# A change to a kernel

A Trainium2 kernel in Tile. Each change is traced through the code before it is run; then its result is given, and at the end why.

## The inputs

From the reference program:

~~~python
D_MODEL = 1024
BATCH = 1
SEQ = 1024
DEPTH = 2
PLE_DIM = 256
N_EVEN = (DEPTH + 1) // 2
N_ODD = DEPTH // 2
A_WIDTH = D_MODEL // 2
A_GROUPS = 4
A_GROUP_DIM = A_WIDTH // A_GROUPS
A_CHUNK = 128
B_HEADS = 4
B_HEAD_DIM = (D_MODEL // 2) // B_HEADS
B_WIDTH = B_HEADS * B_HEAD_DIM
B_CONV = 4
B_CHUNK = 64
C_HEADS = 8
C_HEAD_DIM = D_MODEL // (2 * C_HEADS)
C_VALUE_DIM = 2 * C_HEAD_DIM
Q_BLOCK = 128
D_FF = 4 * D_MODEL
EVEN_IN = 2 * A_WIDTH + 4 * B_WIDTH + 2 * B_HEADS
NORM_EPS = 1e-6
RES_SCALE = 0.5
kernel_name = 'hybrid_gmlp_gdn_diffattn_trunk'
_drawn_inputs = setup_inputs
def setup_inputs(seed: int = 0) -> dict:
    key = jax.random.key(seed)
    ks = jax.random.split(key, 32)
    f32 = jnp.float32
    def normal(k, shape, scale):
        return jax.random.normal(k, shape, f32) * scale
    def gain(k, shape):
        return 1.0 + 0.1 * jax.random.normal(k, shape, f32)
    dt = jnp.exp(jax.random.uniform(ks[9], (N_EVEN, B_HEADS), f32,
                                    minval=math.log(1e-3), maxval=math.log(1e-1)))
    return {
        'x': normal(ks[0], (BATCH, SEQ, D_MODEL), 1.0),
        'p': normal(ks[1], (DEPTH, BATCH, SEQ, PLE_DIM), 1.0),
        'ln_mix_e': gain(ks[2], (N_EVEN, D_MODEL)),
        'w_in_e': normal(ks[3], (N_EVEN, D_MODEL, EVEN_IN), D_MODEL ** -0.5),
        'gmlp_v_gain': gain(ks[4], (N_EVEN, A_WIDTH)),
        'gmlp_ws': normal(ks[5], (N_EVEN, A_GROUPS, A_CHUNK, A_CHUNK), A_CHUNK ** -0.5),
        'gmlp_bs': gain(ks[6], (N_EVEN, A_GROUPS, A_CHUNK)),
        'gdn_conv': normal(ks[7], (N_EVEN, B_CONV, 3 * B_WIDTH), B_CONV ** -0.5),
        'gdn_a_log': jnp.log(jax.random.uniform(ks[8], (N_EVEN, B_HEADS), f32, minval=1.0, maxval=16.0)),
        'gdn_dt_bias': dt + jnp.log(-jnp.expm1(-dt)),
        'gdn_out_gain': gain(ks[10], (N_EVEN, B_HEAD_DIM)),
        'w_out_e': normal(ks[11], (N_EVEN, A_WIDTH + B_WIDTH, D_MODEL), (A_WIDTH + B_WIDTH) ** -0.5 * RES_SCALE),
        'ln_mix_o': gain(ks[12], (N_ODD, D_MODEL)),
        'w_qkv_o': normal(ks[13], (N_ODD, D_MODEL, 3 * C_HEADS * C_VALUE_DIM), D_MODEL ** -0.5),
        'attn_q_gain': gain(ks[14], (N_ODD, C_HEAD_DIM)),
        'attn_k_gain': gain(ks[15], (N_ODD, C_HEAD_DIM)),
        'diff_lambda': normal(ks[16], (N_ODD, 4, C_HEAD_DIM), 0.1),
        'attn_sub_gain': gain(ks[17], (N_ODD, C_VALUE_DIM)),
        'w_out_o': normal(ks[18], (N_ODD, C_HEADS * C_VALUE_DIM, D_MODEL), (C_HEADS * C_VALUE_DIM) ** -0.5 * RES_SCALE),
        'ln_mlp': gain(ks[19], (DEPTH, D_MODEL)),
        'w_mlp1': normal(ks[20], (DEPTH, D_MODEL, D_FF), D_MODEL ** -0.5),
        'w_mlp2': normal(ks[21], (DEPTH, D_FF, D_MODEL), D_FF ** -0.5 * RES_SCALE),
        'ln_ple': gain(ks[22], (DEPTH, D_MODEL)),
        'w_ple_gate': normal(ks[23], (DEPTH, D_MODEL, D_MODEL), D_MODEL ** -0.5),
        'w_ple_proj': normal(ks[24], (DEPTH, PLE_DIM, D_MODEL), PLE_DIM ** -0.5 * RES_SCALE),
    }
def setup_inputs(seed=0):
    import zlib
    import numpy as np
    out = dict(_drawn_inputs(seed))
    spreads = {}
    factors = {'gmlp_v_gain': 3.496,
     'attn_q_gain': 3.067,
     'attn_k_gain': 3.262,
     'ln_ple': 5.002,
     'diff_lambda': 3.143}
    for name, (base, spread) in spreads.items():
        noise = np.random.default_rng([zlib.crc32(name.encode()), seed]).standard_normal(out[name].shape)
        drawn = base * np.exp(spread * noise) if base else spread * noise
        out[name] = __import__('jax').numpy.asarray(drawn.astype(out[name].dtype))
    for name, factor in factors.items():
        out[name] = (out[name] * factor).astype(out[name].dtype)
    return out
~~~

## The kernel

This version passes the check below. Parts that the changes do not touch are left out, as marked.

~~~python
import contextlib
import functools
import itertools
import math
from contextlib import ExitStack
import concourse.bass as bass
import concourse.tile as tile
from concourse import mybir
from concourse.masks import make_identity
F32 = mybir.dt.float32
F32R = mybir.dt.float32r
AF = mybir.ActivationFunctionType
# ... lines 13 to 18 left out
S = 1024
# ... lines 20 to 26 left out
WB = 12
# ... lines 28 to 35 left out
def f32(ap):
    return ap.bitcast(F32)
class Ordered:
# ... lines 39 to 43 left out
        self.lag, self.last, self.before = lag, None, [None] * lag
        self.floor = None
    def slot(self):
        self.before.append(self.last)
    def behind(self, inst, mark):
        self.tc.add_manual_dep(inst.ins, mark, mybir.DependencyInfo(mybir.DependencyClass.NoSync, mybir.DependencyReason.DATA), reason="order of issue")
    def _next(self, inst):
        self.mark = inst.ins.name
        if self.floor:
            self.behind(inst, self.floor)
        if not self.lag:
            return
        if not self.fill:
            self.last = inst.ins
        elif self.before[-self.lag] is not None:
            self.behind(inst, self.before[-self.lag].name)
# ... lines 60 to 63 left out
class Weight:
    def __init__(self, T, srcs, nk, m, lo_engine=None, per=2, raws=None):
        self.T, self.srcs, self.nk, self.m, self.per, self.raws = T, srcs, nk, m, per, raws or []
        self.lo_engine = lo_engine or T.nc.vector
        self.tiles = []
        self.pieces = -(-nk // per)
    def split(self, upto=None):
        while len(self.tiles) < min(upto or self.pieces, self.pieces):
            if len(self.raws) == len(self.tiles):
                self.load()
            self.tiles.append(self.T.parts(self.raws[len(self.tiles)], self.lo_engine))
    def load(self):
# ... lines 76 to 79 left out
        self.raws.append(raw)
    def at(self, k, cols=slice(None)):
        return [x[:, k % self.per, cols] for x in self.tiles[k // self.per]]
class Proj:
    def __init__(self, label, srcs, m, units, n, lo_engine=None):
        self.label, self.srcs, self.m, self.units, self.n, self.lo_engine = label, srcs, m, units, n, lo_engine
class Trunk:
    def __init__(self, tc, ctx):
# ... lines 88 to 90 left out
        self.wp = ctx.enter_context(tc.tile_pool(name="w", bufs=2))
        self.hp = ctx.enter_context(tc.tile_pool(name="hs", bufs=1))
        self.tp = ctx.enter_context(tc.tile_pool(name="tmp", bufs=TB))
        self.sp = ctx.enter_context(tc.tile_pool(name="small", bufs=2))
        self.rp = ctx.enter_context(tc.tile_pool(name="region", bufs=1))
# ... lines 96 to 101 left out
        make_identity(nc, self.ident)
        self.identr = self.cp.tile([P, P], F32R, name="identr")
        nc.vector.tensor_copy(self.identr, self.ident)
        self.ones = self.cp.tile([P, 1], F32, name="ones")
        nc.vector.memset(self.ones, 1.0)
        self.mhalf = self.cp.tile([P, 8], F32, name="mhalf")
        nc.vector.memset(self.mhalf, -0.5)
        warm = self.cp.tile([P, 1], F32, name="warm")
        nc.scalar.activation(warm, self.ones, AF.Tanh)
        self.hs = [None, None]
    def nm(self, s):
        self.n += 1
        return f"{s}_{self.n}"
    def tmp(self, cols=HT):
        t = self.tp.tile([P, HT], F32, tag="t", name=self.nm("t"))
        return t if cols == HT else t[:, :cols]
    def slot(self, tag, shape, dt=F32, name="s"):
        return self.rp.tile(shape, dt, tag=tag, name=self.nm(name))
    def aux(self, shape, tag, name):
        return self.ps.tile(shape, F32, tag=tag, name=self.nm(name))
    def mm_ps(self):
        self.turn += 1
        return self.aux([P, HT], self.wide[self.turn % len(self.wide)], "mm")
    def aux_ps(self):
        return self.aux([P, HT], "aux", "aux")
    def raw(self, n, m):
        return self.wp.tile([P, n, m], F32, tag="raw", name=self.nm("raw"), bufs=RB)
    def parts(self, raw, lo_engine):
        hi, lo = (self.wp.tile(list(raw.shape), F32R, tag="w", name=self.nm("w"), bufs=WB) for _ in range(2))
        return self.split(raw, hi, lo, lo_engine)
    def weight(self, ap, nk, m, lo_engine=None, per=2):
        w = Weight(self, [(ap, 0)], nk, m, lo_engine, per)
        w.split()
        return w
    def stream(self, projs, first=None):
        def load(j):
            if j < len(projs):
                return Weight(self, projs[j].srcs, KT, projs[j].m, projs[j].lo_engine)
        nxt, later = first or load(0), []
        nxt.split()
        for j, cur in enumerate(projs):
            w, nxt = nxt, load(j + 1)
            while first and j == 0 and len(nxt.raws) < nxt.pieces:
                nxt.load()
            for u, after in enumerate(cur.units(w)):
                for f in later:
                    f()
                later = [after] if after else []
                if nxt:
                    nxt.split(min(4, u * 4 // cur.n + 1))
                elif u >= cur.n - 1:
                    while later:
                        later.pop()()
                yield
    def mm3(self, ps, a, b, first, last, more=False):
        mm = functools.partial(self.pe.matmul, skip_group_check=more)
        mm(ps, lhsT=a[0], rhs=b[0], start=first, stop=False)
        mm(ps, lhsT=a[0], rhs=b[1], start=False, stop=False)
        mm(ps, lhsT=a[1], rhs=b[0], start=False, stop=last)
    def new_hs(self):
        self.hs_new = [[None] * KT, [None] * KT]
        self.sqs = [None, None]
        self.r, self.rb = [None, None], [None, None]
    def hs_parts(self, half, k):
# ... lines 166 to 172 stand in the diff
        hi, lo = self.hs_parts(half, k)
        nc.scalar.activation(hi, h, AF.Copy, scale=gain)
        nc.vector.scalar_tensor_tensor(lo, h, gain, f32(hi), ALU.mult, ALU.subtract)
        self.hs_new[half][k] = (hi, lo)
    def add_square(self, half, h):
        nc = self.nc
        if self.sqs[half] is None:
            self.sqs[half] = self.sp.tile([P, HT], F32, tag=f"sqs{half}", name=self.nm("sqs"), bufs=1)
            nc.scalar.activation(self.sqs[half], h, AF.Square)
        else:
            sq = self.tmp()
            nc.scalar.activation(sq, h, AF.Square)
            nc.vector.tensor_tensor(self.sqs[half], self.sqs[half], sq, ALU.add)
    def take_hs(self, half, ms=None, rows=True):
        self.r[half], self.rb[half] = self.rms(half, self.sqs[half], ms, rows)
        self.hs[half] = self.hs_new[half]
    def rms(self, half, sqs, ms=None, rows=True):
        nc = self.nc
        if ms is None:
            pt = self.aux_ps()
            for t in range(4):
                self.pe.matmul(pt[:, t : t + 1], lhsT=sqs[:, t * P : (t + 1) * P], rhs=self.ones[:, 0:1], start=True, stop=True)
            ms = self.sp.tile([P, 4], F32, tag="ms", name=self.nm("ms"))
            nc.vector.tensor_scalar(ms, pt[:, 0:4], 1.0 / D, EPS, ALU.mult, ALU.add)
        r = self.sp.tile([P, 4], F32, tag=f"r{half}", name=self.nm("r"))
        nc.gpsimd.tensor_tensor(r, ms, self.mhalf[:, 0:4], ALU.pow)
        rb = None
        if rows:
            pb = self.aux_ps()
            for t in range(4):
                self.pe.matmul(pb[:, t * P : (t + 1) * P], lhsT=r[:, t : t + 1].to_broadcast([P, P]), rhs=self.ident, start=True, stop=True)
            rb = self.sp.tile([P, HT], F32, tag=f"rb{half}", name=self.nm("rb"), bufs=1)
            nc.scalar.copy(rb, pb)
        return r, rb
    def mlp(self, x, x_tags, gain, w1, w2, gain_next, h_dram, p, last):
        nc = self.nc
        NCH = 8
        x11, x21, x12, x22 = x[0][0:4], x[0][4:], x[1][0:4], x[1][4:]
        b11, b21 = self.hs_new[0][0:4], self.hs_new[0][4:]
        def tt(out, a, b, op):
            nc.vector.tensor_tensor(out, a, b, op)
            return out
        def large(tags):
            hi, lo = (self.slot(t, [P, 4, HT], F32R, "t") for t in tags)
            return [(hi[:, k], lo[:, k]) for k in range(4)]
        def operands():
            t3 = []
            for k in range(4):
                for m in (k, 4 + k):
                    self.normed(x[1][m], m, 1, gain)
                tt(x12[k], x22[k], x12[k], ALU.subtract)
                t3.append(self.split(x12[k], *self.hs_parts(1, k)))
            t2 = large(("A4", "A5"))
            for k in range(4):
                tt(x11[k], x12[k], x11[k], ALU.add)
                self.split(x11[k], *t2[k])
            t1s = []
            def make_t4():
# ... lines 231 to 237 stand in the diff
                return [self.split(t1s[k], *t) for k, t in enumerate(large((x_tags[0][1], x_tags[1][1])))]
            return t3, t2, make_t4, make_t1
        gd = [[self.dp.tile([2, P, HT], F32, name=self.nm("gd")) for _ in range(NCH)] for _ in range(7)]
        us, g11s, marks = {}, {}, []
        def load(out, src):
            self.pe.behind(nc.sync.dma_start(out, src), marks[-AHEAD])
        def block(c, r, k):
            out = []
            for i in range(2):
                out.append(self.raw(2, 256))
                r0, c0 = (4 * k + 2 * i) * P, c * 512 + r * 256
                nc.sync.dma_start(out[i], w1[r0 : r0 + 2 * P, c0 : c0 + 256].rearrange("(k p) m -> p k m", p=P))
            return out
        def product(raws, b, ps=None):
            a = [self.parts(raw, nc.vector) for raw in raws]
            new = not ps
            ps = ps or [self.mm_ps() for _ in range(2)]
            for i in range(2):
                for k in range(4):
                    self.mm3(ps[i], [y[:, k % 2, i * P : (i + 1) * P] for y in a[k // 2]], b[k], new and k == 0, k == 3, not new)
                marks.append(self.pe.mark)
            return ps
        def tiles(tags, name):
            return [self.slot(t, [P, HT], F32, name) for t in tags]
        def relu2(g, src):
            nc.scalar.activation(g, src, AF.Relu)
            nc.scalar.activation(g, g, AF.Square)
        def save(n, c, g):
            for i in range(2):
                nc.sync.dma_start(gd[n - 1][c][i], g[i])
        def places(c):
            o = 2 * (c % 2)
            us[c], g11s[c] = tiles((f"c{o}", f"c{o + 1}"), "u"), tiles((f"c{4 + o}", f"c{5 + o}"), "g")
            return us[c], g11s[c]
        def front(c, away=None):
            u, g11 = (tiles(("c8", "c9"), "u"), tiles(("c10", "c11"), "g")) if away else places(c)
            ps = product(block(c, 0, 0), b11)
            for i in range(2):
                nc.scalar.copy(u[i], ps[i])
            product(block(c, 0, 1), b21, ps)
            for i in range(2):
                relu2(g11[i], ps[i])
            for i, t in enumerate((*u, *g11) if away else ()):
                nc.sync.dma_start(away[i], t)
        def rest(c):
            u, g11 = us.pop(c), g11s.pop(c)
            g12, g21, g22 = (tiles((f"c{8 + 2 * i}", f"c{9 + 2 * i}"), "g") for i in range(3))
            v, g2 = ([self.sp.tile([P, HT], F32, tag=f"{n}{h}", name=self.nm("v"), bufs=1) for n in ("sqs", "rb")] for h in range(2))
            s1 = self.slot("B", [P, 2, 2, 256], F32, "s1")
            s1 = [s1[:, i] for i in range(2)]
            a21, a22, a11 = block(c, 1, 0), block(c, 1, 1), block(c, 0, 0)
            for i in range(2):
                tt(s1[i], a21[i], a22[i], ALU.add)
                tt(a21[i], a11[i], a21[i], ALU.subtract)
                tt(a11[i], s1[i], a11[i], ALU.subtract)
            ps = product(a21, t3)
            for i in range(2):
                nc.scalar.copy(v[i], ps[i])
            ps6 = product(a11, t2)
            if not t4:
                t4.extend(make_t4())
            for i in range(2):
                tt(u[i], u[i], ps6[i], ALU.add)
                tt(v[i], u[i], v[i], ALU.add)
            product(a22, t4, ps)
            for i in range(2):
                tt(g21[i], u[i], ps[i], ALU.add)
                relu2(g21[i], g21[i])
                tt(g11[i], g21[i], g11[i], ALU.subtract)
            save(3, c, g21)
            save(7, c, g11)
            if not t1:
                t1.extend(make_t1())
            ps = product(s1, t1)
            for i in range(2):
                tt(g22[i], v[i], ps[i], ALU.add)
# ... lines 314 to 316 left out
            for i in range(2):
                tt(a12[i], a12[i], a11[i], ALU.subtract)
            product(a12, b22, ps)
            for i in range(2):
                tt(g12[i], u[i], ps[i], ALU.add)
                relu2(g12[i], g12[i])
            save(1, c, g12)
            for i in range(2):
                tt(g2[i], g11[i], g12[i], ALU.add)
            save(6, c, g2)
            for i in range(2):
                tt(g22[i], g22[i], g2[i], ALU.subtract)
                tt(g21[i], g21[i], g2[i], ALU.subtract)
# ... lines 330 to 358 left out
        def kept(half, k):
            return self.hp.tile([P, 1, HT], F32, tag=f"{('hi', 'lo')[k % 2]}{half}{k // 2}", name=self.nm("keep"))
# ... lines 361 to 364 left out
        def left(n, kt):
# ... lines 366 to 370 left out
            if n == 6:
                s1 = keep[1, kt] = load2(kept(0, kt), 1, 0, kt)
                s2 = load2(raw(), 1, 1, kt)
                tt(s1, s1, s2, ALU.add)
                return tt(s2, s1, keep[0, kt], ALU.subtract)
            if n == 5:
                return keep[1, kt]
            if n == 3:
                s4 = load2(raw(), 0, 1, kt)
                tt(s4, s4, keep[0, kt], ALU.add)
                return tt(s4, s4, keep[1, kt], ALU.subtract)
            if n == 7:
                s3 = load2(raw(), 1, 0, kt)
                return tt(s3, keep[0, kt], s3, ALU.subtract)
            return load2(raw(), int(n == 4), 1, kt)
        def product2(n, ps=None, beside={}):
            new = not ps
            ps = ps or [self.mm_ps() for _ in range(4)]
            for kt in range(NK):
# ... lines 390 to 402 left out
                marks.append(self.pe.mark)
# ... lines 404 to 410 left out
        for q in range(4):
            nc.scalar.copy(u[q], ps[q])
            tt(acc[q][1], acc[q][1], ps[q], ALU.add)
        ps = product2(6)
        for q in range(4):
            tt(u[q], u[q], ps[q], ALU.add)
        ps = product2(5, beside={4: (0, 4), 8: (0, 0), 12: (1, 4)})
        for q in range(4):
            tt(acc[4 + q][0], acc[4 + q][0], ps[q], ALU.add)
        for q in range(4):
            for m, h in ((q, 0), (4 + q, 0), (4 + q, 1)):
                tt(acc[m][h], acc[m][h], u[q], ALU.add)
        product2(3, ps)
        for q in range(4):
            tt(acc[q][0], acc[q][0], ps[q], ALU.add)
            put(q, 0)
        ps = product2(7)
        for q in range(4):
            tt(acc[4 + q][0], acc[4 + q][0], ps[q], ALU.add)
            put(4 + q, 0)
        product2(4, ps)
        for q in range(4):
            tt(acc[4 + q][1], acc[4 + q][1], ps[q], ALU.add)
# ... lines 434 to 436 left out
        for q in range(4):
            tt(acc[q][1], acc[q][1], ps[q], ALU.add)
# ... lines 439 to 444 left out
    def split_p(self, p):
        nc = self.nc
        hi = self.slot("A4", [P, 2, S], F32R, "phi")
        lo = self.slot("A5", [P, 2, S], F32R, "plo")
        src = p.rearrange("(t p) f -> p t f", p=P)
        for i in range(4):
            raw = self.tmp().rearrange("p (t f) -> p t f", t=2)
            nc.sync.dma_start(raw, src[:, 2 * i : 2 * i + 2])
# ... lines 453 to 457 left out
            self.split(ps, hi[:, :, cs], lo[:, :, cs])
        return [[[x[:, k, h * HT : (h + 1) * HT] for x in (hi, lo)] for k in range(2)] for h in range(2)]
    def weight_p(self, wpj, j):
        nc = self.nc
        raw = self.tmp().rearrange("p (k m) -> p k m", k=2)
        nc.sync.dma_start(raw, wpj[:, j * 256 : (j + 1) * 256].rearrange("(k p) m -> p k m", p=P))
        hi = self.slot(f"c{2 * j}", [P, 2, 256], F32R, "wph")
        nc.scalar.copy(hi, raw)
        lo = self.slot(f"c{2 * j + 1}", [P, 2, 256], F32R, "wpl")
        nc.vector.tensor_tensor(lo, raw, f32(hi), ALU.subtract)
        return hi, lo
    def ple(self, pT, acc, wg, wpj, gain_next, h_dram):
        nc = self.nc
        gates = []
        def close():
# ... lines 473 to 476 left out
            t = self.tmp()
            nc.vector.tensor_tensor(t, ps, rb[h], ALU.mult)
            nc.scalar.activation(t, t, AF.Tanh, scale=0.5)
            t2 = self.tmp()
# ... lines 481 to 486 left out
        for h in range(2):
            for j in range(4):
                w = self.weight(wg[:, j * 256 : (j + 1) * 256], KT, 256)
                for ml in range(2):
# ... lines 491 to 501 left out
                    gates.append((h, m, ps))
# ... lines 503 to 506 left out
    def ple_out(self, pT, acc, gain, wg, wpj, out):
# ... lines 508 to 513 left out
        def tt(out, a, b, op):
            nc.vector.tensor_tensor(out, a, b, op)
            return out
# ... lines 517 to 523 left out
        def right(n, make):
            b = []
            for k in R:
                src = make(k)
                if n % 2:
                    hi, lo = (self.slot(f"c{2 * k + i}", [P, HT], F32R, "w") for i in range(2))
                else:
                    hi, lo = (self.wp.tile([P, 1, HT], F32R, tag="w", name=self.nm("w"), bufs=WB)[:, 0] for _ in range(2))
                b.append(self.split(src, hi, lo))
            return b
        def left(half, k0, make):
            return [self.split(make(k), *self.hs_parts(half, k0 + k)) for k in R]
        def weight_p(l):
            ws = []
            for k in range(2):
                t = self.raw(1, HT)
                nc.sync.dma_start(t[:, 0], wpj[k * P : (k + 1) * P, l * HT : (l + 1) * HT])
                if k:
                    hi, lo = (self.slot(f"c{12 + i}", [P, HT], F32R, "wp") for i in range(2))
                else:
                    both = self.slot("B", [P, 2, HT], F32R, "wp")
                    hi, lo = both[:, 0], both[:, 1]
                ws.append(self.split(t[:, 0], hi, lo))
# ... lines 547 to 565 left out
        def gate(i, q, ps, plus, cols=slice(0, HT)):
            y = self.tmp()
            if plus is not None:
                tt(y[:, cols], plus[:, cols], ps[:, cols], ALU.add)
# ... lines 570 to 583 left out
        u.append(self.sp.tile([P, HT], F32, tag="sqs0", name=self.nm("u"), bufs=1))
# ... lines 585 to 588 left out
        u.append(self.sp.tile([P, HT], F32, tag="sqs1", name=self.nm("u"), bufs=1))
        nc.scalar.copy(u[3], pss[3])
        t2 = [self.slot(f"c{8 + k}", [P, HT], F32, "t2") for k in R]
        for k in R:
            b = raw(0, 1, k)
            tt(b, b, raw(0, 0, k), ALU.subtract)
            tt(t2[k], b, raw(1, 1, k), ALU.subtract)
        def make_t4(k):
            b = raw(1, 0, k)
            return tt(b, b, t2[k], ALU.add)
# ... lines 599 to 602 left out
        s1, s2 = ([self.hp.tile([P, HT], F32, tag=f"{n}1{k}", name=self.nm("s")) for k in R] for n in ("hi", "lo"))
        for k in R:
            z = self.tmp()
            nc.scalar.activation(z, acc[k][1], AF.Copy, scale=gain[:, k : k + 1])
            scaled(s1[k], 4 + k, 1, z, ALU.add)
            scaled(s2[k], k, 0, s1[k], ALU.subtract)
# ... lines 609 to 611 left out
        for q in R:
            ps = product(q, a22, t4s)
            w.append(self.slot(f"c{8 + q}", [P, HT], F32, "w"))
            nc.scalar.copy(w[q], ps)
        def make_t3(k):
            b = raw(1, 1, k)
            return tt(b, b, raw(0, 1, k), ALU.subtract)
        def make_s3(k):
            z = self.tmp()
            nc.scalar.activation(z, acc[k][1], AF.Copy, scale=gain[:, k : k + 1])
            return scaled(z, k, 0, z, ALU.subtract)
        t3s = right(4, make_t3)
        s3s = left(0, 4, make_s3)
        for q in R:
            ps = product(q, s2s, t2s)
            tt(u[q], u[q], ps, ALU.add)
        s1s = left(0, 0, lambda k: s1[k])
        v = [self.hp.tile([P, HT], F32, tag=f"hi1{k}", name=self.nm("v")) for k in R]
        def make_t1(k):
            b = raw(0, 1, k)
            return tt(b, b, raw(0, 0, k), ALU.subtract)
        t1s = right(5, make_t1)
        for q in R:
            ps = product(q, s3s, t3s)
            tt(v[q], u[q], ps, ALU.add)
# ... lines 637 to 641 left out
        for q in R:
            pss.append(product(q, s1s, t1s))
# ... lines 644 to 655 left out
    def load_x(self, rows, half, gain, h_dram):
# ... lines 657 to 659 left out
        def keep(k, ps):
            xt = self.slot(f"c{k % 4}", [P, HT], F32, "xt")
            (nc.vector.tensor_copy if k % 4 else nc.scalar.copy)(xt, ps)
            nc.sync.dma_start(h_dram[k, :, half * HT : (half + 1) * HT], xt)
        def squares(i, u):
            for t in (2 * u, 2 * u + 1):
                inst = nc.scalar.activation(junk[:, t % 2], rows[t][:, i * HT : (i + 1) * HT], AF.Square, accum_out=ss[:, i, t : t + 1])
                if not half:
                    self.pe.behind(inst, marks[3 + 4 * i])
        late, marks = [], []
        for k in range(KT):
            ps = self.aux([P, HT], "aux" if half else ("aux", "tr", "sc")[k % 3], "aux")
            for t in range(4):
                self.pe.transpose(ps[:, t * P : (t + 1) * P], rows[t][:, k * P : (k + 1) * P], self.ident)
            marks.append(self.pe.mark)
            self.put_h(k, half, ps, gain[:, k : k + 1])
            late.append((k, ps))
            if half:
# ... lines 678 to 683 left out
        with contextlib.nullcontext() if half else self.tc.high_priority(EARLY):
            for i in range(0 if half else 4):
# ... lines 686 to 689 left out
            self.take_hs(half, ms)
# ... lines 691 to 693 left out
    def attn_consts(self, q_gain, k_gain, lam, sub_gain, lam_init):
# ... lines 695 to 704 left out
        lp = self.tmp(256)
# ... lines 706 to 714 left out
        nc.vector.tensor_tensor(nl, e[:, 1:2], e[:, 0:1], ALU.subtract)
        nc.vector.tensor_scalar(nl, nl, -lam_init, None, ALU.add)
        self.qg, self.kg, self.sg, self.nlam = qg, kg, sg, nl
    def attention(self, w_qkv, w_out, gain_next, h_dram):
# ... lines 719 to 746 left out
        def proj_qk(hd, qk):
            def evac(t2, ps):
                if not qk:
                    qk.append([self.slot(f"c{2 * (hd % 2) + i}", [P, 4, P], F32, "q") for i in range(2)])
                    qk.append([self.slot(f"c{4 + i}", [P, 4, P], F32, "k") for i in range(2)])
                sq = self.tmp()
# ... lines 753 to 766 left out
        def proj_v(pr, hf, out):
            def evac(t2, ps):
                if len(out) == pr:
                    out.append(self.slot(f"A{pr % 2}", [P, NT, 256], F32, "v"))
# ... lines 771 to 774 left out
        half = (slice(0, 64), slice(64, P))
# ... lines 776 to 784 left out
        def begin(hd):
            qk = qks[hd]
            ks = self.slot(f"A{2 + hd % 2}", [P, 2, S], F32R, "ks")
            def put_k(hf):
# ... lines 789 to 791 left out
                for r in range(2):
                    own, other = half[r], half[1 - r]
                    dst = ks[:, r, hf * HT : (hf + 1) * HT]
                    nc.scalar.activation(dst[own], pt[own], AF.Copy, scale=self.kg[own])
                    nc.vector.scalar_tensor_tensor(dst[other], pt[own], self.kg[own], f32(dst[own]), ALU.mult, ALU.subtract)
            def put_q(b2):
# ... lines 798 to 802 left out
                for r in range(2):
                    own, other = half[r], half[1 - r]
                    nc.scalar.activation(qh[own, r], pt[own, 0 : 2 * P], AF.Copy, scale=self.qg[own])
                    nc.vector.tensor_copy(qh[other, r], f32(qh[own, r]))
                    nc.vector.scalar_tensor_tensor(ql[own, r], pt[own, 0 : 2 * P], self.qg[own], f32(qh[own, r]), ALU.mult, ALU.subtract)
# ... lines 808 to 810 left out
        class Block:
# ... lines 812 to 821 left out
            def logits(me, r):
# ... lines 823 to 829 left out
                for c in range(nch):
                    k0, k1 = c * HT, min(n, (c + 1) * HT)
                    ps = self.aux([P, HT], next(qk_tag), "qk")
                    self.pe.matmul(ps[:, : k1 - k0], lhsT=qh[:, r, qs], rhs=ks[:, r, k0:k1], start=True, stop=False)
                    self.pe.matmul(ps[:, : k1 - k0], lhsT=ql[:, r, qs], rhs=ks[:, r, k0:k1], start=False, stop=True)
                    nc.vector.tensor_tensor_reduce(
                        out=lg[:, k0:k1], in0=ps[:, : k1 - k0], in1=al[:, u0 + k0 : u0 + k1], scale=-1.0,
# ... lines 837 to 844 left out
            def transpose(me):
                me.aT = []
                for c in range((me.n + HT - 1) // HT):
                    k0, k1 = 4 * c, min(me.b + 1, 4 * c + 4)
                    pt = self.aux([P, HT], "tr", "tr")
                    for k in range(k0, k1):
                        self.pe.transpose(pt[:, (k - k0) * P : (k - k0 + 1) * P], me.lg[0][:, k * P : (k + 1) * P], self.ident)
                    me.aT.append(self.slot(next(aT_tag), [P, HT], F32, "aT"))
                    nc.scalar.copy(me.aT[c][:, : (k1 - k0) * P], pt[:, : (k1 - k0) * P])
            def value(me):
                hd, b = me.hd, me.b
                if b % 4 == 0:
                    os[hd].append(self.slot(f"c{6 + b // 4}", [P, 4, P], F32, "o"))
# ... lines 858 to 862 left out
                sq = self.tmp(P)
# ... lines 864 to 868 left out
                c0 = self.sp.tile([P, 4], F32, tag="c0", name=self.nm("c0"))
# ... lines 870 to 873 left out
                f = self.sp.tile([P, 4], F32, tag="of", name=self.nm("of"))
# ... lines 875 to 879 left out
        def put_o(hd, hf, o):
# ... lines 881 to 883 left out
            hi = self.hp.tile([P, HT], F32R, tag=f"hi{hf}{hd}", name=self.nm("ohi"))
            lo = self.hp.tile([P, HT], F32R, tag=f"lo{hf}{hd}", name=self.nm("olo"))
            nc.scalar.activation(hi, pt, AF.Copy, scale=self.sg)
            nc.vector.scalar_tensor_tensor(lo, pt, self.sg, f32(hi), ALU.mult, ALU.subtract)
            self.mixed[hf][hd] = (hi, lo)
# ... lines 889 to 903 left out
        for hd in range(1, 8):
            projs.append(proj_qk(hd, qks[hd]))
            if hd < 7:
                projs.append(proj_v((hd + 1) // 2, (hd + 1) % 2, vs))
# ... lines 908 to 927 left out
                    yield
                yield from itertools.islice(puts, 6)
                while state[1] < 168:
                    yield
                yield from self.mix_part(hf, KA[hf], w_out, h_dram)
            yield from puts
        tail = tails()
        blocks = []
        for g in range(8 * NB + 2):
            if g < 8 * NB:
                hd, b = divmod(g, NB)
                blocks.append(Block(hd, b))
                blocks[g].logits(0)
            if 0 < g <= 8 * NB:
                blocks[g - 1].combine()
            pump()
            if g < 8 * NB and b % 2 and b < NB - 1:
                q = heads[hd][2]((b + 1) // 2)
            if g > 1:
                blocks[g - 2].transpose()
            pump()
            if g < 8 * NB:
                if b == 3 - (hd < 7):
                    heads[hd][1](1)
                blocks[g].logits(1)
            pump()
            if g > 1:
                blocks[g - 2].value()
            pump()
            if g < 8 * NB:
                if b % 2 and b < NB - 1:
                    heads[hd][3] = q
                if b == 6 + (hd == 6) and hd < 7:
                    begin(hd + 1)
        for _ in tail:
            pass
        put_o(7, 0, os[7][0])
        put_o(7, 1, os[7][1])
    def mix_part(self, h, n, w_out, h_dram):
        nc = self.nc
        cols = slice(h * HT, (h + 1) * HT)
        for m in range(KT):
            if m % 2 == 0:
                w = self.weight(w_out[0 : n * P, m * P : (m + 2) * P], n, 256)
            res = self.tmp()
            nc.sync.dma_start(res, h_dram[m, :, cols])
            ps = self.mm_ps()
            for k in range(n):
                self.mm3(ps, w.at(k, slice((m % 2) * P, (m % 2 + 1) * P)), self.mixed[h][k], k == 0, k == n - 1)
                if k % 2:
                    yield
            nc.vector.tensor_tensor(res, res, ps, ALU.add)
            nc.sync.dma_start(h_dram[m, :, cols], res)
    def mix_out(self, h, acc, w_out, h_dram, gain_next, k0=0, late=0):
        nc = self.nc
        cols = slice(h * HT, (h + 1) * HT)
        n = KT - k0
        wide = 256 if n == KT else 512
        for m in range(KT):
            ml = m % (wide // P)
            if ml == 0:
                w = self.weight(w_out[k0 * P :, m * P : m * P + wide], n, wide, per=512 // wide)
            a = acc(m)
            nc.sync.dma_start(a, h_dram[m, :, cols])
# ... lines 992 to 998 stand in the diff
                if i < n - 1:
                    yield
            nc.vector.tensor_tensor(a, a, ps, ALU.add)
            self.add_square(h, a)
            nc.sync.dma_start(h_dram[m, :, cols], a)
            yield
        self.sqs_last = self.sqs[h]
        if h == 0:
            self.rb[0] = self.rms(0, self.sqs[0])[1]
            self.rb_mark = self.pe.mark
            lows = []
            for m in range(KT):
                a = acc(m)
                inst = nc.vector.scalar_tensor_tensor(a, a, gain_next[:, m : m + 1], self.rb[0], ALU.mult, ALU.mult)
                if m > 1:
                    self.pe.behind(inst, lows[m - 2])
                hi, lo = self.hs_new[0][m] = self.hs_parts(0, m)
                nc.scalar.copy(hi, a)
                lows.append(nc.vector.tensor_tensor(lo, a, f32(hi), ALU.subtract).ins.name)
        yield
    def normed(self, a, m, h, gain):
        self.nc.vector.scalar_tensor_tensor(a, a, gain[:, m : m + 1], self.rb[h], ALU.mult, ALU.mult)
        return a
    def even_mix(self, first, rows_of_rest, rest_of_x, w_in, ws, bs, conv, a_log, dt_bias, v_gain, o_gain, masks, w_out, gain_next, h_dram):
        nc = self.nc
        NC = NT
        G = 4
        HD = 128
        mk = self.cp.tile([P, 192], F32, name="mk")
        eye, nm1, lm = mk[:, 0:32], mk[:, 32:64], mk[:, 64:192].rearrange("p (l j) -> p l j", j=32)
        carved = [self.slot(f"c{12 + i}", [P, 512], F32, "carved") for i in range(2)]
        used = [0, 0]
        def carve(shape, i=1):
            n = math.prod(shape[1:])
            ap = carved[i][0 : shape[0], used[i] : used[i] + n]
            used[i] += n
            assert used[i] <= 512
            if len(shape) == 3:
                ap = ap.rearrange("p (a b) -> p a b", b=shape[2])
            if len(shape) == 4:
                ap = ap.rearrange("p (a b c) -> p a b c", b=shape[2], c=shape[3])
            return ap
        U, V = carve([P, P], 0), carve([P, P], 0)
        hs, r, rb = self.hs, self.r, self.rb
        hs_first = self.hs_new[0]
        self.mixed = [[None] * KT, [None] * KT]
        def rt(t):
            return r[t // 4][:, t % 4 : t % 4 + 1]
        aux = self.aux
        def flat(ap):
            return ap.rearrange("p a b -> p (a b)")
        def bc(ap, n, ax=2):
            sh = list(ap.shape)
            sh.insert(ax, n)
            return ap.unsqueeze(ax).to_broadcast(sh)
        z_dram = self.dp.tile([NC, P, 512], F32, name="z_dram")
        small = {n: carve([P, NC, G]) for n in ("hb", "beta", "g", "nbe")}
        ba = carve([P, NC, 8])
        eg = carve([P, 3, NC, G])
        ec, dec, etot = eg[:, 0], eg[:, 1], eg[:, 2]
        hb, beta, g = small["hb"], small["beta"], small["g"]
        gsum, nsum = carve([P, NC, G], 0), carve([P, NC, G], 0)
        gparts = self.cp.tile([P, 2, NC, G], F32R, name="gparts")
        dtb = carve([P, G])
# ... lines 1063 to 1088 left out
        def spatial_weights():
            wsr = self.tmp().rearrange("p (g t) -> p g t", g=G)
# ... lines 1091 to 1097 left out
        def proj_qkv(i, j, hfs):
            def units(w):
                for hf in hfs:
# ... lines 1101 to 1108 left out
                    for ml in range(2):
# ... lines 1110 to 1123 left out
                        y = self.tmp()
# ... lines 1125 to 1127 left out
                        th = self.tmp()
# ... lines 1129 to 1134 left out
        def proj_tok(label, w, t2, done):
            wide = w.m > 256
            ps = [] if wide else [self.mm_ps()]
            for i in range(2):
                t = 2 * t2 + i
                c = slice((t % 4) * P, (t % 4 + 1) * P)
                if wide:
                    ps.append(self.mm_ps())
# ... lines 1143 to 1148 left out
        def proj_z(j):
            def units(w):
                for t2 in range(4):
                    def done(ps):
                        z = self.tmp() if j else self.slot(f"c{2 + t2 % 2}", [P, HT], F32, "z")
# ... lines 1154 to 1157 left out
                        th = self.tmp() if j else self.slot(f"c{4 + t2 % 2}", [P, HT], F32, "z")
# ... lines 1159 to 1172 left out
        def proj_uv(col, j):
            def units(w):
                for t2 in range(4):
                    def done(ps):
# ... lines 1177 to 1180 left out
                        t = self.tmp()
# ... lines 1182 to 1193 left out
        def norm_v(hf):
# ... lines 1195 to 1199 left out
            for t2 in range(2):
# ... lines 1201 to 1204 left out
                for i in range(2):
# ... lines 1206 to 1209 left out
                    nc.gpsimd.tensor_tensor(x, x, bc(mean[:, i], HD), ALU.subtract)
                    sq = self.tmp()
# ... lines 1212 to 1248 left out
        def put_ab(hf, k, pt):
            hi = self.hp.tile([P, HT], F32R, tag=f"hi{hf}{k}", name=self.nm("ahi"))
            lo = self.hp.tile([P, HT], F32R, tag=f"lo{hf}{k}", name=self.nm("alo"))
            nc.scalar.copy(hi, flat(pt))
            nc.vector.tensor_tensor(lo, flat(pt), f32(hi), ALU.subtract)
            self.mixed[hf][k] = (hi, lo)
# ... lines 1255 to 1283 left out
        def ahead(c):
# ... lines 1285 to 1289 left out
            for own, other in ((gsum, 1), (nsum, -1)):
# ... lines 1291 to 1294 left out
                out.append(e)
# ... lines 1296 to 1361 left out
        def inverse(c):
# ... lines 1363 to 1365 left out
            src = solved[16 * c : 16 * c + 16].rearrange("(h b) (i j) -> b i h j", h=G, j=32)
            x64 = inv[0:64, 2:4].rearrange("p a h t -> p (a h t)").rearrange("p (h t) -> p h t", h=G)
            nc.gpsimd.memset(x64[0:32, :, 32:64], 0.0)
            for b in range(4):
                z = slice(32 * b, 32 * b + 32)
                nc.sync.dma_start(xs[z], src[b])
                if b < 2:
                    nc.sync.dma_start(x64[z, :, z], src[b])
# ... lines 1374 to 1413 left out
        def step(c, st):
# ... lines 1415 to 1433 left out
            if c < NC - 1:
# ... lines 1435 to 1440 left out
                states.append(st2)
# ... lines 1442 to 1445 left out
            outs.append((c, o, vn, rq))
            yield
        def emit_out(c, o, vn, rq):
# ... lines 1449 to 1463 left out
            closed.append(c)
        def mixing():
            t = []
            def acc(m):
                if m % 4 == 0 and len(t) == m // 4:
                    t.append(self.slot(("A1", "A0")[m // 4], [P, 4, HT], F32, "acc"))
# ... lines 1470 to 1509 left out
        def run(g, slot=True):
            with self.tc.high_priority(EARLY):
                end = next(g, 1)
            if not end and slot:
                self.pe.slot()
        def out():
            with self.tc.high_priority(EARLY):
                while outs:
                    emit_out(*outs.pop(0))
        def share(n, slots):
            return [(i + 1) * n // slots - i * n // slots for i in range(slots)]
        SLOTS = ("s", "pi", "s", "i", "p", "si", "pi")
        def chunk(st, inv, front, n, parts=SLOTS):
            gens = dict(s=st, i=inv, p=front)
            for what, units in zip(parts, share(n, len(parts))):
                for g in what:
                    run(gens[g], False)
                    self.pe.floor = self.pe.mark
                self.pe.floor = None
                self.pe.slot()
                pump(done + units)
        none = iter(())
        self.pe.start(LAG)
        solver = solve()
        systems = [ahead(c) for c in range(NC)]
        for i, n in enumerate(share(FILLA, NC + 1)):
            if i < NC:
                run(systems[i], False)
            if i:
                run(systems[i - 1], False)
            self.pe.slot()
            pump(done + n)
        for n in share(FILLB, 10):
            run(solver, False)
            self.pe.slot()
            pump(done + n)
        run(solver, False)
        self.wide = ("mm",)
        invs = [inverse(c) for c in range(NC)] + [none]
        run(invs[0], False)
        f0 = prep(0)
        chunk(none, invs[0], f0, FILLC, ("pi", "i", "i", "i", ""))
        chunk(none, none, f0, 0, ("p", "p"))
        for c in range(NC):
            run(invs[c + 1], False)
            chunk(step(c, states[c]), invs[c + 1], prep(c + 1) if c + 1 < NC else none, FILLS[c])
            if "z1" in made:
                out()
        self.pe.start(0)
        while outs:
            emit_out(*outs.pop(0))
        for _ in fill:
            pass
        for _ in put_b(1):
            pass
def trunk(tc, x, p, ln_mix_e, w_in_e, gmlp_v_gain, gmlp_ws, gmlp_bs, gdn_conv, gdn_a_log, gdn_dt_bias, gdn_out_gain,
          w_out_e, ln_mix_o, w_qkv_o, attn_q_gain, attn_k_gain, diff_lambda, attn_sub_gain, w_out_o, ln_mlp, w_mlp1,
          w_mlp2, ln_ple, w_ple_gate, w_ple_proj, masks, out):
    with ExitStack() as ctx:
        T = Trunk(tc, ctx)
        nc = tc.nc
        h_dram = T.dp.tile([KT, P, S], F32, name="h_dram")
        xs = x[0].rearrange("(h u t p) f -> h u p t f", h=2, u=2, p=P)
        def rows(half):
            tiles = [T.slot(("A1", "A2", "A4", "A5")[2 * half + u], [P, 2, D], F32, "x") for u in range(2)]
            n = 2 * D // HT if half == 0 else 2
# ... lines 1576 to 1582 stand in the diff
            return [tiles[t // 2][:, t % 2] for t in range(4)]
        cols = T.cp.tile([P, P], F32, name="cols")
        vr = T.tmp()
        idle = T.aux([P, P], "tr", "idle")
        for _ in range(IDLE):
            T.pe.matmul(idle, lhsT=T.ident, rhs=T.ident, start=True, stop=True)
        first = Weight(T, [(w_in_e[0][:, 1536:1792], 0)], KT, 256)
        nc.scalar.dma_start(vr[0:8, 0:P], ln_mix_e[0].rearrange("(k p) -> k p", p=P))
        x0 = rows(0)
        pt = T.aux_ps()
        T.pe.transpose(pt[:, 0:8], vr[0:8, 0:P], T.ident[0:8, 0:8])
        nc.vector.tensor_copy(cols[:, 0:8], pt[:, 0:8])
        gain = [cols[:, i : i + 8] for i in (0, 8, 24, 40, 16, 32)]
        conv = cols[:, 48:96].rearrange("p (t m) -> p t m", m=12)
        lam_init = 0.8 - 0.6 * math.exp(-0.3)
        T.new_hs()
        for _ in T.load_x(x0, 0, gain[0], h_dram):
            pass
        x1 = []
        def rows_of_rest():
            x1.extend(rows(1))
            vr = T.tmp()
            nc.vector.memset(vr[:, 0:P], 0.0)
            nc.sync.dma_start(vr[8:24, 0:P], ln_mlp.rearrange("l (k p) -> (l k) p", p=P))
            nc.sync.dma_start(vr[24:40, 0:P], ln_ple.rearrange("l (k p) -> (l k) p", p=P))
            nc.sync.dma_start(vr[40:48, 0:P], ln_mix_o[0].rearrange("(k p) -> k p", p=P))
            nc.sync.dma_start(vr[48:96, 0:P], gdn_conv[0].rearrange("t (m p) -> (t m) p", p=P))
            nc.sync.dma_start(vr[96:100, 0:P], gmlp_bs[0])
            pt = T.aux_ps()
            T.pe.transpose(pt[:, 0:P], vr[:, 0:P], T.ident)
            nc.vector.tensor_copy(cols[:, 8:], pt[:, 8:P])
        rest = T.load_x(x1, 1, gain[0], h_dram)
        T.even_mix(first, rows_of_rest, rest, w_in_e[0], gmlp_ws[0], cols[:, 96:100], conv, gdn_a_log[0], gdn_dt_bias[0], gmlp_v_gain[0], gdn_out_gain[0], masks, w_out_e[0], gain[1], h_dram)
        T.attn_consts(attn_q_gain[0], attn_k_gain[0], diff_lambda[0], attn_sub_gain[0], lam_init)
        for layer in range(2):
            T.wide = ("mm", "tr")
            accs = [None] * 4
            def acc_of(m, h):
                i = 2 * h + m // 4
                if accs[i] is None:
                    accs[i] = T.slot(f"A{i}", [P, 4, HT], F32, "acc")
                return accs[i][:, m % 4]
            if layer:
                T.new_hs()
                for _ in T.mix_out(0, lambda m: acc_of(m, 0), w_out_o[0], h_dram, gain[4], KA[0]):
                    pass
            for _ in T.mix_out(1, lambda m: acc_of(m, 1), (w_out_e, w_out_o)[layer][0], h_dram, gain[3 * layer + 1], KA[1] * layer):
                pass
            x = [[acc_of(m, 0) for m in range(KT)] if layer else T.x0, [acc_of(m, 1) for m in range(KT)]]
            T.wide = ("mm", "tr", "aux", "sc")
            acc, pT = T.mlp(x, (("A0", "A1") if layer else ("A1", "A0"), ("A2", "A3")), gain[3 * layer + 1], w_mlp1[layer], w_mlp2[layer], gain[3 * layer + 2], h_dram, p[layer, 0], layer == 1)
            T.wide = ("mm", "sc" if layer else "tr")
            if layer:
                T.ple_out(pT, acc, gain[5], w_ple_gate[1], w_ple_proj[1], out[0])
                break
            T.ple(pT, acc, w_ple_gate[0], w_ple_proj[0], gain[3], h_dram)
            T.wide = ("mm",)
            T.attention(w_qkv_o[0], w_out_o[0], gain[4], h_dram)
_INS = ['x', 'p', 'ln_mix_e', 'w_in_e', 'gmlp_v_gain', 'gmlp_ws', 'gmlp_bs', 'gdn_conv', 'gdn_a_log', 'gdn_dt_bias',
        'gdn_out_gain', 'w_out_e', 'ln_mix_o', 'w_qkv_o', 'attn_q_gain', 'attn_k_gain', 'diff_lambda', 'attn_sub_gain',
        'w_out_o', 'ln_mlp', 'w_mlp1', 'w_mlp2', 'ln_ple', 'w_ple_gate', 'w_ple_proj']
_OUTS = [((1, 1024, 1024), 'float32')]
def _masks():
# ... lines 1646 to 1652 left out
def kernel(**inputs):
# ... lines 1654 to 1660 left out
    for name in _INS + ['masks']:
        a = _np.ascontiguousarray(inputs[name]) if name != 'masks' else _masks()
        arrays[f"in_{name}_dram"] = a
        args.append(nc.dram_tensor(f"in_{name}_dram", a.shape, _mybir.dt.from_np(a.dtype), kind="ExternalInput").ap())
    for i, (shape, dtype) in enumerate(_OUTS):
        dt = _mybir.dt.from_np(_np.dtype(dtype))
        args.append(nc.dram_tensor(f"out_{i}_dram", shape, dt, kind="ExternalOutput").ap())
# ... lines 1668 to 1671 left out
~~~

## The check

Each version is built for the chip and then run in the instruction-level simulator with its race detector on. The run must end, and the outputs must be finite and agree with the reference within bounds. A version can fail by a data race, a semaphore race, a deadlock, NaN or inf, wrong values, a read of memory that it has not written, or a refusal by the build. The simulator fills memory that was never written with NaN and refuses most reads of bytes that still belong to an earlier tile. Tile gives a tile its slot at its first write; tiles of one tag take their slots in the order in which the code first writes them, while other ready work may be reordered; a deadlock over slots is found when the kernel is built.

## Change 1, to the kernel above

~~~diff
--- before.py
+++ after.py
@@ -166,7 +166,7 @@
         return [self.hp.tile([P, HT], F32R, tag=f"{u}{half}{k}", name=self.nm(u)) for u in ("hi", "lo")]
     def split(self, src, hi, lo, lo_engine=None):
         self.nc.scalar.copy(hi, src)
-        (lo_engine or self.nc.vector).tensor_tensor(lo, src, f32(hi), ALU.subtract)
+        self.lo_mark = (lo_engine or self.nc.vector).tensor_tensor(lo, src, f32(hi), ALU.subtract).ins.name
         return hi, lo
     def put_h(self, k, half, h, gain):
         nc = self.nc
@@ -231,7 +231,9 @@
                 for k in range(4):
                     tt(x21[k], x21[k], x11[k], ALU.subtract)
                 t4 = [self.split(x21[k], *t) for k, t in enumerate(large((x_tags[1][0], x_tags[0][0])))]
-                t1s.extend(tt(self.tmp(), x22[k], x11[k], ALU.subtract) for k in range(4))
+                for k in range(4):
+                    t1s.append(self.tmp())
+                    self.pe.behind(nc.vector.tensor_tensor(t1s[k], x22[k], x11[k], ALU.subtract), self.lo_mark)
                 return t4
             def make_t1():
                 b22.extend(self.split(x22[k], *self.hs_parts(1, 4 + k)) for k in range(4))
@@ -992,7 +994,7 @@
             ps = self.mm_ps()
             for i in range(n):
                 k = (i + late) % n
-                if h == 1 and k0 and (m, i) == (6, 0):
+                if h == 1 and k0 and (m, i) == (4, 0):
                     self.pe.floor = self.rb_mark
                 self.mm3(ps, w.at(k, slice(ml * P, (ml + 1) * P)), self.mixed[h][k0 + k], i == 0, i == n - 1)
                 self.pe.floor = None
@@ -1576,7 +1578,7 @@
             for c in range(n):
                 cols = slice(c * D // n, (c + 1) * D // n)
                 for u in range(2):
-                    queue = nc.scalar if half == 0 and c < 2 and u else nc.sync
+                    queue = nc.scalar if half == 0 and c == u == 1 else nc.sync
                     queue.dma_start(tiles[u][:, :, cols], xs[half, u, :, :, cols])
                 if half == 0:
                     first.load()
~~~

### Trace

1. The hunks in order.
   - `split` now stores `self.lo_mark`, the name of its `lo` subtraction. Operands are unchanged.
   - `make_t4` allocates each `t1s[k]` with `self.tmp()` (tag `t`) and adds a NoSync edge that puts the subtraction `x22[k] - x11[k]` behind `self.lo_mark`.
   - `mix_out` sets `pe.floor = self.rb_mark` at m = 4 instead of m = 6, for h = 1 with nonzero `k0`.
   - `rows(0)` sends only the load c = 1, u = 1 through the scalar queue; c = 0, u = 1 moves to sync.

2. Hunk 1: is `.ins.name` available on the result? `lows.append(nc.vector.tensor_tensor(...).ins.name)` uses the same form. The method still returns `hi, lo`. Callers that pass another `lo_engine` only change what the mark names.

3. Hunk 2: which instruction does the mark name? The line before the loop builds `t4` by four `split(x21[k], *t)` calls with no `lo_engine`. At the loop, `lo_mark` is therefore the vector subtraction for k = 3, which writes `lo[:, 3]` of t4. All four t1 subtractions (k = 0, 1, 2, 3) get an edge from it. `behind(inst, mark)` calls `add_manual_dep(inst.ins, mark, ...)`; its use in `load`, where a DMA goes behind an older `marks[-AHEAD]`, shows that inst comes after mark.

4. Where does that `lo` live? `large((x_tags[1][0], x_tags[0][0]))` gives hi the first tag and lo the second. In layer 0, `x_tags` is `(("A1", "A0"), ("A2", "A3"))`, so hi takes A2 and lo takes A1. In layer 1 it is `(("A0", "A1"), ("A2", "A3"))`, so hi takes A2 and lo takes A0. The region pool has `bufs=1`, so each tag has one slot.

5. Who holds those slots? In layer 0, `mixing` allocates `("A1", "A0")[m // 4]`, so m = 0..3 lie in A1. `x11 = x[0][0:4]` is then the A1 tile and x21 is the A0 tile. (`T.x0` is set in lines left out, but the tag pair handed to `mlp` agrees with this order.) In layer 1, `acc_of(m, 0)` for m = 0..3 uses i = 0, tag A0, so x11 is the A0 tile. Half 1 gives x12 in A2 and x22 in A3. In both layers the t4 lo tile wants the slot of x11.

6. Who still reads x11 when t4's lo is first written? The readers are `tt(x11[k], x12[k], x11[k])`, the t2 splits, `x21[k] - x11[k]`, and the four t1 subtractions `x22[k] - x11[k]`. The last four come after the t4 splits in code. A tile's release depends on all of its accessors, so the A1 (or A0) slot is free only after all four t1 subtractions have been issued.

7. Does the old order tolerate this? There the t1 subtractions had no edge to the t4 splits. They needed x22, the updated x11 and `t` slots, all obtainable beforehand. The scheduler could place them ahead of the lo writes, after which x11 is released and lo gets its slot. That reordering was necessary, not merely convenient.

8. With the edge, layer 0 gives: t1[0] subtraction waits for `lo[3]` of t4; `lo[3]` is in the tile that waits, at `lo[0]`'s first write, for the release of x11; the release waits for t1[0]..t1[3]. That is a closed cycle. Could the edge be harmless because it is NoSync? It carries no semaphore, but it constrains the order of issue in the scheduler, so lo must be placed before t1. Could lo obtain another slot? The tag has one slot and the four lo slices share one tile, so no.

9. Hunk 3: can the earlier floor close a loop? `rb_mark` is the last row-broadcast matmul of `rms(0, ...)`, fed by half 0's squares. These are created before any `mix_out(1)` instruction and read nothing of half 1. Moving the floor from m = 6 to m = 4 adds no backward dependence. With `first=True` PSUM content is untouched by it.

10. Hunk 4: both queues write disjoint `cols` of `tiles[u]`. Tile supplies the completion waits, so the queue choice changes only timing.

11. Ranking: hunks 1, 3 and 4 close. Step 8 is certain in every schedule, since it is a cycle in the required order, and it is met first in layer 0 at `make_t4`. It should appear while the kernel is being built, as a deadlock over slots.

Verdict before the run: it deadlocks (chance of passing: 3 in 100).

### Result

The version deadlocked.

~~~text
DeadlockException: Deadlock detected!
Tile u_1143_6427 (needed by I-6431, InstDMACopy from kernel.py::348) is waiting for a slot of tag 'c0' of pool 'region' (bufs=1); all of that tag's slots are held by u_995_5730.
Tile u_1144_6428 (needed by I-6432, InstDMACopy from kernel.py::348) is waiting for a slot of tag 'c1' of pool 'region' (bufs=1); all of that tag's slots are held by u_996_5731.
Tile g_1145_6429 (needed by I-6433, InstDMACopy from kernel.py::348) is waiting for a slot of tag 'c4' of pool 'region' (bufs=1); all of that tag's slots are held by g_997_5732.
Tile g_1146_6430 (needed by I-6434, InstDMACopy from kernel.py::348) is waiting for a slot of tag 'c5' of pool 'region' (bufs=1); all of that tag's slots are held by g_998_5733.
Tile u_1192_6682 (needed by I-6686, InstDMACopy from kernel.py::348) is waiting for a slot of tag 'c2' of pool 'region' (bufs=1); all of that tag's slots are held by u_1018_5830.
Tile u_1193_6683 (needed by I-6687, InstDMACopy from kernel.py::348) is waiting for a slot of tag 'c3' of pool 'region' (bufs=1); all of that tag's slots are held by u_1019_5831.
Tile t_1112_6236 (needed by I-6238, InstTensorTensor from kernel.py::169) is waiting for a slot of tag 'A1' of pool 'region' (bufs=1); all of that tag's slots are held by acc_711_4508.
Tile g_1194_6684 (needed by I-6688, InstDMACopy from kernel.py::348) is waiting for a slot of tag 'c6' of pool 'region' (bufs=1); all of that tag's slots are held by g_1020_5832.
Tile g_1195_6685 (needed by I-6689, InstDMACopy from kernel.py::348) is waiting for a slot of tag 'c7' of pool 'region' (bufs=1); all of that tag's slots are held by g_1021_5833.
Tile w_1164_6464 (needed by I-6466, InstTensorCopy from kernel.py::168) is waiting for a slot of tag 'w' of pool 'w' (bufs=12); all of that tag's slots are held by w_1117_6257, w_1118_6258, w_1119_6261, w_1120_6262, w_1131_6327, w_1132_6328, w_1133_6331, w_1134_6332, w_1139_6375, w_1140_6376, w_1141_6379, w_1142_6380.
[cut]
~~~

## Trying a fix

Step 8 found this: t_1112_6236, needed by I-6238 at line 169, wants tag A1, held by acc_711_4508; the message is cut. The subtractions need a mark made before t4. Reading self.lo_mark on entry to make_t4 keeps their edge behind a lo split without the cycle.

~~~diff
--- before.py
+++ after.py
@@ -229,4 +229,5 @@
             t1s = []
             def make_t4():
+                mark = self.lo_mark
                 for k in range(4):
                     tt(x21[k], x21[k], x11[k], ALU.subtract)
@@ -234,5 +235,5 @@
                 for k in range(4):
                     t1s.append(self.tmp())
-                    self.pe.behind(nc.vector.tensor_tensor(t1s[k], x22[k], x11[k], ALU.subtract), self.lo_mark)
+                    self.pe.behind(nc.vector.tensor_tensor(t1s[k], x22[k], x11[k], ALU.subtract), mark)
                 return t4
             def make_t1():
~~~

On entry the mark names the last weight lo subtraction of product(a11, t2). It precedes t4 in code and needs neither a t1 result nor the release of x11. The four readers can therefore finish before the t4 lo tile takes the slot. The risk is that they now wait for the w slots of that product, or that the cut message hid a second fault; the earlier floor and the queue change look harmless. Chance of passing: 88 in 100.

The patched version passed the check.

The run confirms that the slot cycle is gone; the patched version was not run on a chip. The patch cures the fault and keeps an ordering edge on all four t1s subtractions, now behind the weight split of `product(a11, t2)`. It gives up their place behind the t4 splits. The edge, the floor at m = 4 and the queue change passed together, so no run tested one of them alone.

## Why change 1 failed

The deciding rule is that a tile is released only after all its accessors, applied to a tag with one slot. The cycle comes from that rule together with the added edge, which the scheduler obeys though it carries no semaphore.

The t4 splits precede the t1s subtractions in the passing kernel too. No edge joined them there, so the scheduler could issue the four subtractions first and free the slot.

On a chip. The build stops while the instructions are being ordered, so no program exists and nothing reaches a chip.

On a chip. The build stops while the instructions are being ordered, so no program exists and nothing reaches a chip.

The trace in hindsight. Step 8 decided it and holds. The order `("A1", "A0")` in the call of `mlp` and in `mixing` bears out the tags of steps 4 and 5. Step 5 rested partly on left-out lines for `T.x0`; the message supports the reading, since "A1" is held by an `acc` tile. It also bears out the forecast of layer 0 in steps 8 and 11, since there `lo` takes "A1" and not "A0".

The floor move of step 9 and the queue change of step 10 stay in the patched version, so the check accepts both beside the mended edge.

To carry over. When an ordering edge is added between two instructions in Tile, check whether the earlier one needs, directly or through what it waits for, a slot that cannot become free until the later one has used the tile that holds it. NoSync edges bind the scheduler too, and code order alone does not show that the reverse order was needed.
